# A change to a kernel

A Trainium2 kernel in raw Bass. Each change is traced through the code before it is run; then its result is given, and at the end why.

## The inputs

From the reference program:

~~~python
D_MODEL = 2048
BATCH = 1
SEQ = 256
DEPTH = 1
N_BRANCH = 4
BRANCH_W = 1024
POOL_W = BRANCH_W
POOL_WINDOWS = (2, 4, 8, 16)
POOL_GROUPS = len(POOL_WINDOWS)
POOL_GW = POOL_W // POOL_GROUPS
SGU_W = BRANCH_W
SGU_HEADS = 8
SGU_HD = SGU_W // SGU_HEADS
CHUNK = 128
N_Q_HEADS = 16
N_KV_HEADS = 2
Q_PER_KV = N_Q_HEADS // N_KV_HEADS
HEAD_DIM = 64
ATTN_W = N_Q_HEADS * HEAD_DIM
KV_W = N_KV_HEADS * HEAD_DIM
WINDOW = 128
BLOCK = 128
NUM_BUCKETS = 32
MAX_DISTANCE = 128
CONV_W = BRANCH_W
CONV_K = 31
ALPHA = (2 * DEPTH) ** 0.25
BETA = (8 * DEPTH) ** -0.25
LN_EPS = 1e-5
IN_SPLITS = (POOL_W, POOL_W,
             SGU_W, SGU_W, SGU_W,
             ATTN_W, KV_W, KV_W, ATTN_W,
             2 * CONV_W, CONV_W,
             N_BRANCH * D_MODEL)
D_IN = sum(IN_SPLITS)
SPLIT_POINTS = [int(p) for p in np.cumsum(IN_SPLITS)[:-1]]
MEM_LEN = 256
EPS = 1e-6
NEG = -1e30
BIG = 1e30
NSA_HEADS = 8
NSA_KV_HEADS = 2
NSA_GROUP = NSA_HEADS // NSA_KV_HEADS
NSA_DK = 128
def setup_inputs(seed=0):
    out = dict(first_inputs(seed))
    for name, value in second_inputs(seed + 1).items():
        if name != "x":
            out[name + "_2"] = value
    return out
def setup_inputs(seed=0):
    import zlib
    import numpy as np
    out = dict(_drawn_inputs(seed))
    spreads = {}
    factors = {'pool_scale': 5.426,
     'sgu_ln_g': 8.0,
     'sgu_ln_b': 8.0,
     'sgu_b': 4.556,
     'attn_sinks': 8.0,
     'rel_bias': 4.983,
     'conv_b': 8.0,
     'conv_ln_g': 6.306,
     'conv_ln_b': 6.868,
     'g_q_2': 3.012,
     'g_kc_2': 7.906,
     'g_ks_2': 5.666,
     'g_kw_2': 5.455,
     'b_gk_2': 3.682,
     'g_gla_out_2': 3.175,
     'g_cross_2': 8.0,
     'g_mem_2': 8.0,
     'g_cq_2': 8.0,
     'g_ck_2': 8.0,
     'g_ffn_2': 8.0}
    for name, (base, spread) in spreads.items():
        noise = np.random.default_rng([zlib.crc32(name.encode()), seed]).standard_normal(out[name].shape)
        drawn = base * np.exp(spread * noise) if base else spread * noise
        out[name] = jnp.asarray(drawn.astype(out[name].dtype))
    for name, factor in factors.items():
        out[name] = (out[name] * factor).astype(out[name].dtype)
    return out
~~~

## The kernel

This version passes the check below. Parts that the changes do not touch are left out, as marked.

~~~python
import math
from contextlib import ExitStack
import concourse.bass as bass
import numpy as np
from concourse import mybir
F32 = mybir.dt.float32
F32R = mybir.dt.float32r
BF16 = mybir.dt.bfloat16
ALU = mybir.AluOpType
ACT = mybir.ActivationFunctionType
AX = mybir.AxisListType.X
P = 128
NT = 2
D = 2048
# ... lines 15 to 25 left out
MADE = ((0, 3), (3, 5), (5, 7))
# ... lines 27 to 32 stand in the diff
    at, out = 0, {}
# ... lines 34 to 37 left out
PP, PP_N = offsets([("conv_w", 248), ("conv_b", 8), ("sgu_b", 8), ("g_mix", 16), ("g_mem", 16), ("g_cross", 16),
# ... lines 39 to 41 left out
CC, CC_N = offsets([("ident", 128), ("upper", 256), ("sel", 144), ("diag", 128), ("anyvis", 2), ("cmp", 240),
# ... lines 43 to 50 left out
S2 = dict(ql=(2584, 3096), kl=(3096, 3608), vl0=(3608, 4120), vl1=(4120, 4632), rl0=(4648, 5160), rl1=(5160, 5672),
          q0=(0, 512), q1=(512, 1024), kcvc=(1024, 1536), ksvs=(1536, 2048), kwvw=(2048, 2560))
FAR = [(1, 0), (2, 64), (3, 192)]
# ... lines 54 to 60 stand in the diff
        4600, 4601, 4602, 4614, 4802, 4814, 4901, 4902, 5000, 5001, 5301, 5302, 5314, 5400, 5414, 5500, 5702, 5714,
# ... lines 62 to 66 left out
    conv=[6802, 6814, 6814, 6900, 6900, 6901, 6901, 6902, 6902, 7002, 7102, 7202, 7302, 7402, 7502, 7702, 7814, 8000,
# ... lines 68 to 71 left out
        14614, 14814, 14914, 15014, 15114, 15202, 15414, 15602, 15614, 15914, 16002, 16002, 16202, 16202, 16400,
# ... lines 73 to 127 stand in the diff
        self.value = {x: i + 1 for i, x in enumerate(names)}
    def up(self, name):
        self.n += 1
        assert self.value[name] == self.n, (name, self.n)
        return self.sem, 1
    def at(self, name):
        return self.sem, self.value[name]
class Steps:
    def __init__(self, sem):
        self.sem, self.n = sem, 0
    def up(self):
        self.n += 1
        return self.sem, 1
    def last(self):
        return self.sem, self.n
# ... lines 143 to 145 left out
    def wait_ge(self, sem, value):
        if self.passed.get(sem.name, 0) < value:
            self.passed[sem.name] = value
            self.engine.wait_ge(sem, value)
class Ring:
    def __init__(self, tile, lo, n):
        self.tile, self.lo, self.n, self.next = tile, lo, n, 0
# ... lines 153 to 171 left out
    def __init__(self, name, w, n, kts, op, kind, dst=None, after=(), rows=False, k0=0, flip=False, index=0):
        self.name, self.w, self.n, self.kts, self.op, self.kind = name, w, n, kts, op, kind
        self.dst, self.after, self.rows, self.k0, self.flip, self.index = dst, after, rows, k0, flip, index
        self.per = w.shape[2]
        self.slot = None
class Operand:
    def __init__(self, hi, lo, ready):
        self.hi, self.lo, self.ready = hi, lo, ready
# ... lines 180 to 183 left out
def body(nc, dr, out, ctx):
    def sem(name):
        return ctx.enter_context(nc.semaphore(name))
# ... lines 187 to 202 left out
    def at(reg, shape, dt=F32, off=0):
        count[0] += 1
        return nc.alloc_sbuf_tensor_at(f"t{count[0]}_{reg}", [P] + list(shape), dt, offset=where[reg] + int(off))
# ... lines 206 to 211 left out
        lo, hi = PP[name]
        return pp[:, lo + a:(hi if b is None else lo + b)]
    def con(name, a=0, b=None):
        lo, hi = CC[name]
        return cc[:, lo + a:(hi if b is None else lo + b)]
    ident = con("ident")
    banks = [ctx.enter_context(nc.psum_tensor(f"ps{i}", [P, 512], F32)) for i in range(8)]
# ... lines 219 to 241 left out
    su = at("H2", [NT, 1024])
    sg = at("H3", [NT, 1024])
# ... lines 244 to 250 stand in the diff
    rows2 = at("R0", [2, 1024])
    merged = at("M0", [NT, D])
    G = at("W", [NT, 512])
    X = at("H0", [NT, D])
    memT32 = at("M0", [16, 256])
    mem_tok = at("H4", [NT, D])
# ... lines 257 to 291 left out
    csq = at("H2", [8, P])
    sums = at("H6", [2, 1024])
# ... lines 294 to 299 stand in the diff
    co = at("H3", [NT, 512])
# ... lines 301 to 308 left out
        made, o = {}, 0
# ... lines 310 to 322 left out
    def signals(thread, pe="", act="", dve=""):
        made = {}
        for engine, names in (("pe", pe), ("act", act), ("dve", dve)):
            names = names.split() if isinstance(names, str) else names
            if names:
                made[engine] = Marks(sem(f"s_{thread}_{engine}"), names)
        return made
    def turned(*keys):
        return [f"t{k}" for k in keys]
    def each(n, *names):
        return [f"{x}{i}" for i in range(n) for x in names]
    dve_step = Steps(sem("s_dve_step"))
# ... lines 335 to 343 left out
    sgu_s = signals("sgu", each(4, "mix"), "root", "var rows mask mix0 mix1 out0 mix2 mix3 out1")
    yb_s = signals("yb", turned(0, 2, 4, 6), turned(0, 2, 4, 6), turned(0, 2, 4, 6))
# ... lines 346 to 375 left out
    cr_s = signals("cr", "", "root", "var r")
    cross_s = [signals(f"cross{i}", "scores turned product", "exp out", "max sum copy") for i in range(4)]
# ... lines 378 to 385 stand in the diff
    x_s = signals("x", "", ["x0a"] + each(8, "x"), ["x0a"] + each(8, "x"))
    def operand(reg, kts, of, pick):
# ... lines 388 to 391 left out
    xop = operand("A", 16, lambda k: x_s, lambda k: f"x{k // 2}" if k else "x0a")
# ... lines 393 to 403 left out
    units = []
# ... lines 405 to 409 left out
    yc_turned, yd_turned = yc_s["pe"].at("t6"), yd_s["pe"].at("t6")
    def in1(name, kind, dst=None, after=(), index=0):
        lo, hi = S1[name]
# ... lines 413 to 446 left out
    def in2(name, n, kind, dst=None):
# ... lines 448 to 469 left out
    for n in range(11):
        unit(f"fg{n}", dr["w_gu"][n], 512, 16, fop, "fgate", index=n)
# ... lines 472 to 491 stand in the diff
                chunks.append((couples[i][k], at_c[k]))
                at_c[k] += 1
            else:
# ... lines 495 to 502 stand in the diff
# ... lines 503 to 535 left out
    hi = Marks(sem("s_hi"), [x for d in split_of for x in pieces(d)])
    lo = Marks(sem("s_lo"), [x for d in split_of for x in pieces(d)])
    OUT_ACT = dict(keep=1, silu=1, sigma=1, gate=1, mem=1, keep2=1, silu2=1, cq=1, fgate=1)
    OUT_DVE = dict(silu=1, glu=1, first=1, more=2, alpha=1, silu2=1, add=1, fgate=1, up=1, final=1)
    def outs_of(counts, once):
        names = []
        for name in sorted(ended, key=ended.get):
            u = of[name]
            for t in range(1 if u.kind in ("hid", "ga") else NT):
# ... lines 545 to 556 stand in the diff
        for x, y in (("P6", "U"), ("P7", "V"), ("P5", "V5")):
# ... lines 558 to 574 stand in the diff
    for i, pair_ in enumerate(couples):
        for u in pair_:
# ... lines 577 to 579 left out
    def emptied(name, t):
# ... lines 581 to 586 stand in the diff
    landed = {}
    for name in (["x0a"] + [f"x{g}" for g in range(8)] + "cc rel pp toep b conv_rows sgu_rows sgu_w pool_m pool_w x "
                 "mem memT ln_rows w2 gl".split()):
        landed[name] = sem(f"s_land_{name}")
    stored = sem("s_stored")
# ... lines 592 to 604 left out
        order = [x for x in units if x.kind in ("first", "more")]
# ... lines 606 to 612 left out
    te, se, ve = nc.tensor, nc.scalar, nc.vector
    def sync_program():
        sp = Engine(nc.sync)
        def load(name, dst, src):
            nc.sync.dma_start(dst, src).then_inc(landed[name], 16)
# ... lines 618 to 629 left out
        def others():
# ... lines 631 to 645 left out
            sp.wait_ge(*sgu_s["dve"].at("rows"))
            load("pool_m", pm[:], dr["pool_mat"])
            sp.wait_ge(*yb_s["pe"].at("t6"))
            load("pool_w", pw[:], dr["pool_w"])
            yield
            sp.wait_ge(*ya_s["pe"].at("t6"))
# ... lines 652 to 660 stand in the diff
            yield
            sp.wait_ge(*ended_mm("cv"))
# ... lines 663 to 721 left out
# ... lines 722 to 731 stand in the diff
# ... lines 732 to 745 left out
        def attend(sig, j, bank, nh, nk, scores, L, PT, values, after, reader="dve", copier="act"):
# ... lines 747 to 849 left out
        def pool():
            yield
# ... lines 852 to 858 stand in the diff
# ... lines 859 to 861 left out
                made.then_inc(*pool_s["pe"].up(f"mix{i}"))
# ... lines 863 to 882 left out
                yield from turns(mop_s, (4 * n, 4 * n + 2), pool, tiles_of(merged), [joined.at((f"b0{n}", 1, "sum"))])
# ... lines 884 to 1153 left out
        def ffn_norm():
            for n in range(5):
                yield
        background = Background("pe", dict(
            bias_table=bias_table(), attention_start=attention_start(), attention_part0=attention_part(0),
            attention_part1=attention_part(1), attention_end=attention_end(), conv=conv(), sgu=sgu(), pool=pool(),
            finish_one=finish_one(), mem_stats=mem_stats(), ln_one=ln_one(), nsa_prep=nsa_prep(), compress=compress(),
            gla=gla(), gla_ahead=gla_ahead(), gla_norms=gla_norms(), nsa_part0=nsa_part(0), nsa_part1=nsa_part(1),
# ... lines 1162 to 1172 stand in the diff
            u, c = chunks[d]
            h, l = whi[:, d % NH, :], wlo[:, d % NH, :]
            ps = [product_bank(u, t) for t in range(NT)]
            for k in range(2):
                kt, cols = 2 * c + k, slice(512 * k, 512 * k + 512)
                pe.wait_ge(*hi.at((d, k)))
# ... lines 1179 to 1209 left out
        def sum_bank(x):
            u = of.get(x[0])
            b = 2 * u.slot + x[1] if u else sevens[x[0]][x[1]]
# ... lines 1213 to 1219 stand in the diff
        def down(d):
            u, c = chunks[d]
            s = split_no[d] % NH
            pe.wait_ge(*lo.at((d, 1)))
            for j, (x, op, a, b, k) in enumerate(terms(d)):
                if op is S:
                    piece = next(i for i, y in enumerate(MADE) if a in range(*y))
# ... lines 1227 to 1235 stand in the diff
                    sum_at[x] = sum_bank(x)
# ... lines 1237 to 1276 left out
        for d in range(len(chunks)):
# ... lines 1278 to 1280 left out
            elif chunks[d][0].rows:
# ... lines 1282 to 1288 stand in the diff
            if d == 6:
                pe.wait_ge(landed["cc"], 16)
            background.serve(100 * d + 14)
    def scalar_program():
        act = Engine(se)
        def rounded(sig, kts, op, bank_of, scale=1.0, scales=None, after=lambda kt: []):
# ... lines 1295 to 1307 left out
        def copied(sig, kts, dst, bank_of, scale=1.0, after=()):
# ... lines 1309 to 1410 left out
        def pool():
            yield
# ... lines 1413 to 1419 stand in the diff
# ... lines 1420 to 1425 left out
        def finish_one():
# ... lines 1427 to 1458 left out
        def norm_root(sig, name, ring, n, rows=P):
# ... lines 1460 to 1655 left out
        def ffn_norm():
            for n in range(4):
                act.wait_ge(*joined.at((f"wc{n}", 1)))
                if n:
                    act.wait_ge(*fn_s["act"].at(f"sq{n - 1}"))
                for t in range(NT):
                    made = se.activation(G[:, t, :], X[:, t, n * 512:(n + 1) * 512], ACT.Square,
                                         accum_out=xst[:, t, n:n + 1, 0])
                made.then_inc(*fn_s["act"].up(f"sq{n}"))
# ... lines 1665 to 1670 stand in the diff
            yield
            act.wait_ge(*made_s["dve"].at("feed sums"))
# ... lines 1673 to 1682 stand in the diff
        def down_in():
            for i, (a, b) in enumerate(MADE):
                yield
                yield
                yield
                act.wait_ge(*made_s["dve"].at(f"sums{i}"))
                se.activation(S[0][:, a:b], S32[1][:, a:b], ACT.Copy).then_inc(*made_s["act"].up(f"hi{i}"))
                yield
                yield
        def down_out():
            for i in (11, 12):
                act.wait_ge(*over(i, "P1"))
                act.wait_ge(*(made_s["dve"].at("12U 11") if i == 12 else z_s["pe"].at("t42")))
                se.activation(G[:, 0, :], banks[sevens[i]["P1"]][:], ACT.Copy).then_inc(*made_s["act"].up(f"P1 {i}"))
                for j in range(8):
                    yield
        c1, c2, c3, cm, cl, cg_ring, ck, ca, cb, cn = rings()
        background = Background("act", dict(
            bias_table=bias_table(), attention_start=attention_start(), attention_part0=attention_part(0),
            attention_part1=attention_part(1), attention_end=attention_end(), conv=conv(), sgu=sgu(), pool=pool(),
            finish_one=finish_one(), mem_stats=mem_stats(), ln_one=ln_one(), nsa_prep=nsa_prep(), compress=compress(),
# ... lines 1704 to 1710 stand in the diff
                return
            n, k = width(d), split_no[d]
            if k >= NH:
                act.wait_ge(*mm.at((split_of[k - NH], 1)))
            if d < EARLY:
                split_early(d, 0)
                split_early(d, 1)
                return
            if part(d) in (1, 2):
                act.wait_ge(*summed.at((u.index, c, ("T1 T3", "T2 T4")[part(d) - 1])))
            else:
                act.wait_ge(*landed_raw(d))
            se.activation(whi[:, k % NH, 0:n], raw_of(d)[:, 0:n], ACT.Copy).then_inc(*hi.up((d, 1)))
# ... lines 1724 to 1726 left out
        def split_early(d, k):
            p = slice(512 * k, 512 * k + 512)
            act.wait_ge(early_landed[d][k], 16)
            se.activation(whi[:, d % NH, p], raw[:, d, p], ACT.Copy).then_inc(*hi.up((d, k)))
        def evacuate(u, t):
            ps, name = banks[2 * u.slot + t], u.name
# ... lines 1733 to 1738 stand in the diff
                d = u.dst(t)
                made = se.activation(d, ps[:, 0:u.n], ACT.Copy)
# ... lines 1741 to 1797 left out
    def vector_program():
        dve = Engine(ve)
        def rest(sig, kts, op, bank_of, scale=1.0, scales=None):
# ... lines 1801 to 2403 left out
        def ffn_norm():
            yield from idle(4)
            r = keepers[:, 6:8]
            dve.wait_ge(*fn_s["act"].at("sq3"))
            ve.tensor_reduce(r, xst[:, :, :, 0], AX, ALU.add).then_inc(*dve_step.up())
            dve.wait_ge(*dve_step.last())
            ve.tensor_scalar(r, r, 1.0 / D, None, ALU.mult).then_inc(*dve_step.up())
            dve.wait_ge(*dve_step.last())
            root(fn_s, RMS_EPS, "var", "root", "r", r)
            dve.wait_ge(*fn_s["dve"].at("r"))
            ve.tensor_scalar(half[:, 0:2], r, 0.5, None, ALU.mult).then_inc(*dve_step.up())
# ... lines 2415 to 2420 stand in the diff
            dve.wait_ge(*fop_s["dve"].at("t14"))
            ve.tensor_tensor(whole[:].rearrange("p c (k t) n -> p (c k) (t n)", k=2), fop.hi[:, 12:16, :].bitcast(F32),
                             fop.lo[:, 12:16, :].bitcast(F32), ALU.add).then_inc(*dve_step.up())
            yield
            dve.wait_ge(*dve_step.last())
            ve.tensor_tensor(s[:, :, 0, :], a21, a22, ALU.add).then_inc(*dve_step.up())
            ve.tensor_tensor(s[:, :, 2, :], a11, a21, ALU.subtract)
            yield
            dve.wait_ge(*dve_step.last())
            ve.tensor_tensor(s[:, :, 1, :], s[:, :, 0, :], a11, ALU.subtract).then_inc(*dve_step.up())
            dve.wait_ge(*dve_step.last())
            ve.tensor_tensor(s[:, :, 3, :], a12, s[:, :, 1, :], ALU.subtract).then_inc(*made_s["dve"].up("feed sums"))
            yield
            yield
# ... lines 2435 to 2443 stand in the diff
                        dve.wait_ge(*made_s["dve"].at(f"{x} {i}"))
                    ve.tensor_tensor(out, a, b, ALU.add).then_inc(*made_s["dve"].up(f"{name} {i}"))
# ... lines 2446 to 2453 stand in the diff
                add("W", u12, u12, p5, "V")
                add("V5", u22, v, p5)
                yield
        def down_in():
            for i, (a, b) in enumerate(MADE):
                k = slice(2 * a, 2 * b)
                whole, s = S32[0][:, a:b], S32[1][:, a:b]
# ... lines 2461 to 2515 left out
        background = Background("dve", dict(
            bias_table=bias_table(), attention_start=attention_start(), attention_part0=attention_part(0),
            attention_part1=attention_part(1), attention_end=attention_end(), conv=conv(), sgu=sgu(), pool=pool(),
            finish_one=finish_one(), mem_stats=mem_stats(), ln_one=ln_one(), nsa_prep=nsa_prep(), compress=compress(),
# ... lines 2520 to 2526 stand in the diff
                return
            n, k = width(d), split_no[d]
            if d < EARLY:
                split_early(d, 0)
                split_early(d, 1)
                return
            if part(d) == 0:
                sums_of(d)
            dve.wait_ge(*hi.at((d, 1)))
            ve.tensor_tensor(wlo[:, k % NH, 0:n], raw_of(d)[:, 0:n], whi[:, k % NH, 0:n].bitcast(F32),
                             ALU.subtract).then_inc(*lo.up((d, 1)))
# ... lines 2538 to 2556 left out
        def split_x(name, a, b):
            dve.wait_ge(*x_s["act"].at(name))
            ve.scalar_tensor_tensor(out=xop.lo[:, a:b, :], in0=X32[:, a:b, :], scalar=1.0,
                                    in1=xop.hi[:, a:b, :].bitcast(F32), op0=ALU.mult,
                                    op1=ALU.subtract).then_inc(*x_s["dve"].up(name))
        def split_early(d, k):
            p = slice(512 * k, 512 * k + 512)
            dve.wait_ge(*hi.at((d, k)))
# ... lines 2565 to 2582 stand in the diff
            elif u.kind == "glu":
                d = u.dst(t)
                dve.wait_ge(*ended_mm(name, t))
                dve.wait_ge(*kept.at(("dg" + name[2], t)))
# ... lines 2587 to 2592 stand in the diff
                made = ve.scalar_tensor_tensor(out=d, in0=g, scalar=1.0, in1=ps[:], op0=ALU.add, op1=ALU.mult)
                if u.kind == "more":
                    made.then_inc(*joined.up((name, t)))
                    dve.wait_ge(*joined.at((name, t)))
                    ve.tensor_tensor(m, m, g, ALU.add).then_inc(*joined.up((name, t, "sum")))
# ... lines 2598 to 2672 left out
    up = np.ones((P, 256))
# ... lines 2674 to 2713 left out
    arrays, dr = {}, {}
# ... lines 2715 to 2717 left out
        return nc.dram_tensor(name, a.shape, mybir.dt.from_np(a.dtype), kind="ExternalInput").ap()
    def pack(name, blocks, per):
        flat, spans, off = [], [], 0
# ... lines 2721 to 2731 left out
    wide = [k for k in S1 if k != "kv"]
# ... lines 2733 to 2755 left out
    def rows(v, n=P):
# ... lines 2757 to 2790 left out
~~~

## The check

Each version is built for the chip and then run in the instruction-level simulator with its race detector on. The run must end, and the outputs must be finite and agree with the reference within bounds. A version can fail by a data race, a semaphore race, a deadlock, NaN or inf, wrong values, a read of memory that it has not written, or a refusal by the build. The simulator fills memory that was never written with NaN and refuses most reads of bytes that still belong to an earlier tile.

## Change 1, to the kernel above

~~~diff
--- before.py
+++ after.py
@@ -27,6 +27,8 @@
 FEED = ("aaaaab0b3b1b20b312ab",) + ("aaaa0b3a1b20b3b1b2ab",) * 9 + ("a" * 8 + "b" * 8,)
 DOWN = ("aaaaaa" "03b1a2b" "03b1a2b" "03b1a2b" "03b1a2b" "03b1a2b" "03b1a2b" "ababaabb",
         "aaa" "03a1b2a" "03b1a2b" "03a1b2a" "03b1a2b" "03a1b2a" "03b1a2b" "03a1b2a" "bbbabb")
+FRONT = ("aaaa0b3a1b20b3b1b2ab",) * 7
+FRONTS = range(13, 13 + len(FRONT))
 MIXED = [i for i, order in enumerate(FEED) if "0" in order]
 SLOPES = [2.0 ** -(h + 1) for h in range(8)]
 def offsets(sizes):
@@ -54,7 +56,7 @@
 CLOSE = [(C, s, 384 + 32 * s * (s - 1) + C * 16 * s) for s in range(1, 4) for C in range(4)]
 GLA_BANKS = ((4,), (5, 4))
 AT = dict(
-    loads=[1501, 1701, 1702, 1714, 1800, 6714, 15202, 18501, 26414, 27700, 28901, 35702, 41214, 46902],
+    loads=[1501, 1701, 1702, 1714, 1800, 6714, 15202, 18501, 30214, 30414, 38314, 38502, 44014, 49702],
     bias_table=[1400, 1500, 1501],
     attention_start=[1114, 1300, 1301, 1301, 1302, 1302, 1314, 2001, 2002, 2002, 2014],
     attention_part0=[2100, 2101, 2314, 2400, 2414, 3514, 3700, 3701, 3914, 4001, 4014, 4100, 4114, 4200, 4414, 4501,
@@ -73,55 +75,57 @@
         16400, 16401],
     sgu=[15202, 15602, 15814, 15914, 16002, 16102, 16202, 17914, 18000, 18001, 18002, 18014, 18100, 18101, 18102,
         18114, 18200, 18302, 18314, 18314, 18401, 18401, 18500, 18500, 18501],
-    pool=[25914, 26014, 26100, 26100, 26101, 26101, 26102, 26102, 26114, 26200, 26201, 26201, 26202, 26202, 26214,
-        26214, 26300, 26314, 26400, 26400, 26401, 26401, 26402, 26402, 26414],
-    finish_one=[35114, 35200, 35200, 35201, 35201, 35202, 35202, 35214, 35214, 35300, 35300, 35301, 35700, 35701,
-        35701, 35702],
-    mem_stats=[36002, 36102, 36114, 36202, 36301, 36414, 36502, 36514, 36602, 36802, 37002],
-    ln_one=[37214, 37214, 37914, 38714, 38714, 38714, 38914, 39014, 39102, 39114, 39114, 39200, 39200, 39214, 39314,
-        39414, 39500, 39500, 39501, 39501, 39602, 39702, 39802, 39814, 39814, 39900, 39900, 39914, 40014, 40114,
-        40200, 40200, 40201, 40201],
-    nsa_prep=[45400, 45400, 45414, 45600, 45602, 45614, 45801, 45914, 46214, 46600, 46902, 46914, 47001, 47102, 47114,
-        47114, 47200, 47201, 47301, 47302],
-    compress=[46902, 46914, 46914, 47001, 47001, 48614, 49414, 49600, 49614, 49700, 49702, 50000, 50101, 50102, 50314,
-        50400, 50401, 50801, 50802, 50902, 50914, 51014, 51014, 51102, 51102, 51114, 51114, 51201, 51201, 51202,
-        51202, 51302, 51302, 51314, 51314, 51401, 51401, 51402, 51414, 51501, 51700, 51701, 51701, 51702, 51702,
-        51714, 51901, 52101, 52102, 52102, 52114],
-    gla=[41301, 41302, 41400, 41401, 41401, 41402, 41414, 41701, 41901, 41902, 41902, 41914, 41914, 42000, 42000,
-        42001, 42101, 42102, 42102, 42114, 42401, 42402, 42602, 42900, 43200, 43201, 43414, 43800, 44114, 44200,
-        44302, 44314, 44400, 44401, 44602, 44914, 44914, 45014, 45514, 45901, 45902, 45914, 46214, 46600, 46902,
-        46914, 47102, 47114, 47200, 47201, 47302, 47314, 49414, 49614, 49700, 49714, 50001, 50814, 51001, 51002,
-        51002, 51014, 51014, 51102, 51201, 51302, 51314, 51314, 51400],
-    gla_ahead=[42114, 42402, 42614, 42901, 43201, 43414, 43800, 44200, 44401, 44602, 44914, 45014, 45914, 46214,
-        46600, 46914],
-    gla_norms=[44114, 44302, 44314, 45514, 45901, 45902, 46902, 47102, 47114, 47314, 47502, 47601],
-    nsa_part0=[47302, 47314, 47514, 47600, 47601, 47602, 47701, 47702, 48002, 48014, 48100, 48101, 48114, 48214,
-        48402, 48414, 48501, 48502, 48502, 48514, 48714, 48902, 48914, 49200, 49201, 49600, 49601, 49602, 49614,
-        49614, 49700, 50014, 50100, 50214, 50314, 50314, 50400, 50501, 50502, 50614, 50714],
-    nsa_part1=[47302, 47314, 47514, 47600, 47601, 47602, 47701, 47702, 48014, 48100, 48102, 48114, 48114, 48214,
-        48501, 48502, 48514, 48614, 49200, 49201, 49600, 49601, 49602, 49614, 49614, 49700, 50014, 50100, 50214,
-        50314, 50314, 50400, 50502, 50514, 50614, 50714],
-    cross_in=[52902, 52914, 52914, 53000, 53302, 53314, 53314, 53400, 53702, 53714, 53714, 53800, 54214, 54300, 54300,
-        54301],
-    cross_norm=[52814, 53214, 53614, 54014, 54014],
-    cross_q=[54814, 54820, 54820, 54821],
-    cross_rms=[54814, 54822],
-    cross0=[54821, 54823, 54826, 54827, 54828, 54829],
-    cross1=[54822, 54824, 54827, 54828, 54830, 54831],
-    cross2=[54822, 54824, 54829, 54830, 54832, 54835],
-    cross3=[54823, 54825, 54831, 54832, 54834, 54836],
-    cross_out=[54833, 54834, 54901, 54902],
-    ffn_in=[55202, 55214, 55302, 55314, 55402, 55414, 55502, 55514, 55614, 55700, 55802, 55814, 55914, 56000, 56101,
-        56102, 58002, 58014, 58202, 58214, 60002, 60014, 60202, 60214, 62002, 62014, 62202, 62214, 64002, 64014,
-        64202, 64214, 66002, 66014, 66202, 66214, 68002, 68014, 68202, 68214, 70002, 70014, 70202, 70214, 72002,
-        72014, 72202, 72214, 74002, 74014, 74202, 74214, 75902, 75914, 76002, 76014, 77302, 77314, 77402, 77414],
-    ffn_norm=[55200, 55300, 55501, 55700, 55700],
-    feed_in=[56200, 56202, 56214, 56300, 56314],
-    feed_out=[57414, 57414, 59414, 59414, 61414, 61414, 63414, 63414, 65414, 65414, 67414, 67414, 69414, 69414, 71414,
-        71414, 73414, 73414, 75414, 75414],
-    down_in=[77314, 77414, 77514, 77600, 77614, 78214, 78414, 78614, 78800, 78914, 79614, 79814, 80014, 80200, 80314],
-    down_out=[82014, 82014, 82114, 82114, 82214, 82214, 82314, 82314, 88014, 88014, 88014, 88114, 88114, 88114, 88214,
-        88214])
+    pool=[26414, 26514, 26600, 26600, 26601, 26601, 26602, 26602, 26614, 26700, 26701, 26701, 26702, 26702, 26714,
+        26714, 26800, 29214, 29300, 29301, 29301, 29302, 29302, 29314],
+    finish_one=[37914, 38000, 38000, 38001, 38001, 38002, 38002, 38014, 38201, 38202, 38202, 38214, 38500, 38501,
+        38501, 38502],
+    mem_stats=[38802, 38902, 38914, 39002, 39101, 39214, 39302, 39314, 39402, 39602, 39802],
+    ln_one=[40014, 40014, 40714, 41514, 41514, 41514, 41714, 41814, 41902, 41914, 41914, 42000, 42000, 42014, 42114,
+        42214, 42300, 42300, 42301, 42301, 42402, 42502, 42602, 42614, 42614, 42700, 42700, 42714, 42814, 42914,
+        43000, 43000, 43001, 43001],
+    nsa_prep=[48200, 48200, 48214, 48400, 48402, 48414, 48601, 48714, 49014, 49400, 49702, 49714, 49801, 49902, 49914,
+        49914, 50000, 50001, 50101, 50102],
+    compress=[49702, 49714, 49714, 49801, 49801, 51414, 52214, 52400, 52414, 52500, 52502, 52800, 52901, 52902, 53114,
+        53200, 53201, 53601, 53602, 53702, 53714, 53814, 53814, 53902, 53902, 53914, 53914, 54001, 54001, 54002,
+        54002, 54102, 54102, 54114, 54114, 54201, 54201, 54202, 54214, 54301, 54500, 54501, 54501, 54502, 54502,
+        54514, 54701, 54901, 54902, 54902, 54914],
+    gla=[44101, 44102, 44200, 44201, 44201, 44202, 44214, 44501, 44701, 44702, 44702, 44714, 44714, 44800, 44800,
+        44801, 44901, 44902, 44902, 44914, 45201, 45202, 45402, 45700, 46000, 46001, 46214, 46600, 46914, 47000,
+        47102, 47114, 47200, 47201, 47402, 47714, 47714, 47814, 48314, 48701, 48702, 48714, 49014, 49400, 49702,
+        49714, 49902, 49914, 50000, 50001, 50102, 50114, 52214, 52414, 52500, 52514, 52801, 53614, 53801, 53802,
+        53802, 53814, 53814, 53902, 54001, 54102, 54114, 54114, 54200],
+    gla_ahead=[44914, 45202, 45414, 45701, 46001, 46214, 46600, 47000, 47201, 47402, 47714, 47814, 48714, 49014,
+        49400, 49714],
+    gla_norms=[46914, 47102, 47114, 48314, 48701, 48702, 49702, 49902, 49914, 50114, 50302, 50401],
+    nsa_part0=[50102, 50114, 50314, 50400, 50401, 50402, 50501, 50502, 50802, 50814, 50900, 50901, 50914, 51014,
+        51202, 51214, 51301, 51302, 51302, 51314, 51514, 51702, 51714, 52000, 52001, 52400, 52401, 52402, 52414,
+        52414, 52500, 52814, 52900, 53014, 53114, 53114, 53200, 53301, 53302, 53414, 53514],
+    nsa_part1=[50102, 50114, 50314, 50400, 50401, 50402, 50501, 50502, 50814, 50900, 50902, 50914, 50914, 51014,
+        51301, 51302, 51314, 51414, 52000, 52001, 52400, 52401, 52402, 52414, 52414, 52500, 52814, 52900, 53014,
+        53114, 53114, 53200, 53302, 53314, 53414, 53514],
+    cross_in=[55702, 55714, 55714, 55800, 56102, 56114, 56114, 56200, 56502, 56514, 56514, 56600, 57014, 57100, 57100,
+        57101],
+    cross_norm=[55614, 56014, 56414, 56814, 56814],
+    cross_q=[57614, 57620, 57620, 57621],
+    cross_rms=[57614, 57622],
+    cross0=[57621, 57623, 57626, 57627, 57628, 57629],
+    cross1=[57622, 57624, 57627, 57628, 57630, 57631],
+    cross2=[57622, 57624, 57629, 57630, 57632, 57635],
+    cross3=[57623, 57625, 57631, 57632, 57634, 57636],
+    cross_out=[57633, 57634, 57701, 57702],
+    ffn_in=[58002, 58014, 58102, 58114, 58202, 58214, 58302, 58314, 58414, 58500, 58602, 58614, 58714, 58800, 58901,
+        58902, 60802, 60814, 61002, 61014, 62802, 62814, 63002, 63014, 64802, 64814, 65002, 65014, 66802, 66814,
+        67002, 67014, 68802, 68814, 69002, 69014, 70802, 70814, 71002, 71014, 72802, 72814, 73002, 73014, 74802,
+        74814, 75002, 75014, 76802, 76814, 77002, 77014, 78702, 78714, 78802, 78814, 80102, 80114, 80202, 80214],
+    ffn_norm=[58000, 58100, 58301, 58500, 58500],
+    front_in=[18700, 18714, 18814, 18900, 18914],
+    front_out=[22114, 22114, 24114, 24114, 26114, 26114, 28914, 28914, 31714, 31714, 34514, 34514, 37314, 37314],
+    feed_in=[59000, 59002, 59014, 59100, 59114],
+    feed_out=[60214, 60214, 62214, 62214, 64214, 64214, 66214, 66214, 68214, 68214, 70214, 70214, 72214, 72214, 74214,
+        74214, 76214, 76214, 78214, 78214],
+    down_in=[80114, 80214, 80314, 80400, 80414, 81014, 81214, 81414, 81600, 81714, 82414, 82614, 82814, 83000, 83114],
+    down_out=[84814, 84814, 84914, 84914, 85014, 85014, 85114, 85114, 90814, 90814, 90814, 90914, 90914, 90914, 91014,
+        91014])
 class Marks:
     def __init__(self, sem, names):
         self.sem, self.n = sem, 0
@@ -244,7 +248,7 @@
     wsT = at("H4", [8, P])
     pa = at("H5", [NT, 1024])
     pg = at("H1", [NT, 1024])
-    mixT = at("H2", [8, 256])
+    mixT = at("H6", [8, 256])
     pw = at("H4", [8, 256])
     py = at("H0", [NT, 1024])
     pm = at("R0", [NT, 4, 256])
@@ -294,6 +298,9 @@
     R32 = [at("M1", [2, 4, P]), at("R0", [2, 4, P], off=4096)]
     R = [at("M1", [2, 4, P], F32R), at("R0", [2, 4, P], F32R, 4096)]
     cross_sums = [at("M0", [NT, 512], off=4096), at("R0", [NT, 512])]
+    front_sums = [at("H2", [2, 512], off=4096 * t) for t in range(NT)]
+    X32s = [at("H3", [2, 4, P], off=4096 * i) for i in range(2)]
+    XS = [at("H3", [2, 4, P], F32R, 4096 * i) for i in range(2)]
     S32 = [at("A", [7, 4, P], off=14336 * i) for i in range(2)]
     S = [at("A", [7, 4, P], F32R, 14336 * i) for i in range(2)]
     cqT = at("M0", [NT, 512], off=4096)
@@ -378,8 +385,9 @@
     coop_s = signals("coop", turned(0, 2), turned(0, 2), turned(0, 2))
     fop_s = signals("fop", turned(*range(0, 16, 2)), turned(*range(0, 16, 2)), turned(*range(0, 16, 2)))
     z_s = signals("z", turned(*range(0, 44, 2)), turned(*range(0, 44, 2)), turned(*range(0, 44, 2)))
-    made_s = signals("made", "", ["feed hi"] + [f"P1 {i}" for i in MIXED] + each(len(MADE), "hi")
-                     + ["P1 11", "P1 12"], ["feed sums", "feed lo"]
+    made_s = signals("made", "", ["front hi"] + [f"P1 {i}" for i in FRONTS] + ["feed hi"] + [f"P1 {i}" for i in MIXED] + each(len(MADE), "hi")
+                     + ["P1 11", "P1 12"], ["front sums", "front lo"]
+                     + [f"{x} {i}" for i in FRONTS for x in "U V W V5 C0 C1 C2 C3".split()] + ["feed sums", "feed lo"]
                      + [f"{x} {i}" for i in MIXED for x in "U V W V5 C0 C1 C2 C3".split()] + each(len(MADE), "sums", "lo")
                      + [f"{x} {i}" for i in (11, 12) for x in "11 U V 12U 21 12 V5 22".split()])
     fn_s = signals("fn", "", each(4, "sq") + ["root"], "var r half")
@@ -472,20 +480,29 @@
         unit(f"fu{n}", dr["w_gu"][11 + n], 512, 16, fop, "up", index=n)
     for n in range(4):
         unit(f"fd{n}", dr["w_down"][n], 512, 44, Z, "final", index=n)
-    chunks, of, wide = [], {}, 0
-    for u in units:
-        of[u.name] = u
-        u.slot = (wide + (not u.rows)) % 2
-        wide += not u.rows
-        assert u.kts % u.per == 0 and u.per * u.n <= 1024, u.name
-        if u.kind not in ("fgate", "up", "final"):
-            chunks += [(u, c) for c in range(u.kts // u.per)]
+    of = {u.name: u for u in units}
+    assert all(u.kts % u.per == 0 and u.per * u.n <= 1024 for u in units)
     couples = [(of[f"fg{i}"], of[f"fu{i}"]) for i in range(11)] + [(of[f"fd{i}"], of[f"fd{i + 1}"]) for i in (0, 2)]
-    for i, order in enumerate(FEED + DOWN):
+    couples += [(of[x], of[y]) for x, y in (("g32", "g33"), ("a0", "a1"), ("ag0", "ag1"), ("g10", "g11"),
+                                            ("g12", "g13"), ("g00", "g01"), ("g02", "g03"))]
+    sides = [i % 2 for i in range(13)] + [1, 0, 1, 1, 1, 1, 1]
+    paired = {u.name: (i, j) for i, pair_ in enumerate(couples) for j, u in enumerate(pair_)}
+    chunks, wide = [], 0
+    order_of = [x.name for x in units]
+    for one, other in (("b32", "ag1"), ("b33", "b32")):
+        order_of.remove(one)
+        order_of.insert(order_of.index(other) + 1, one)
+    for i in (1, 0):
+        for n in (0, 2):
+            order_of.remove(f"b{i}{n}")
+            order_of.insert(order_of.index(f"g{i}{n + 1}") + 1, f"b{i}{n}")
+    def couple(i):
+        order = (FEED + DOWN + FRONT)[i]
         mixes, q = order.count("0"), {x: -1 for x in "0123"}
-        at_c = [mixes if i > 10 else 0] * 2
+        late = i not in (11, 12)
+        at_c = [0 if late else mixes] * 2
         for k, u in enumerate(couples[i]):
-            u.slot = 2 * (i % 2) + k
+            u.slot = 2 * sides[i] + k
         for x in order:
             if x in "ab":
                 k = "ab".index(x)
@@ -495,8 +512,29 @@
                 q[x] += 1
                 of[f"mix{i}.{q[x]}.{x}"] = u = Unit(f"mix{i}.{q[x]}.{x}", couples[i][x == "3"].w, 512, 2,
                                                     couples[i][0].op, "mix", index=i)
-                chunks.append((u, q[x] + (6 if i < 11 else 0)))
-        assert at_c == [couples[i][0].kts // 2 - (mixes if i < 11 else 0)] * 2, at_c
+                chunks.append((u, q[x] + (6 if late else 0)))
+        assert at_c == [couples[i][0].kts // 2 - (mixes if late else 0)] * 2, at_c
+    for name in order_of:
+        u = of[name]
+        if name not in paired:
+            u.slot = (wide + (not u.rows)) % 2
+            wide += not u.rows
+            chunks += [(u, c) for c in range(u.kts // u.per)]
+        elif paired[name][1] == 0:
+            couple(paired[name][0])
+    def sum_of(i, t, j):
+        if i < 13:
+            return cross_sums[t][:, j, :]
+        u = couples[i][j]
+        return front_sums[t][:, j, :] if u.kind == "gate" else u.dst(t)
+    def cross_free(i):
+        if i in MIXED:
+            return [joined.at((f"fu{i - 1}", 1))] if i > MIXED[0] else []
+        name = couples[i][0].name
+        if name[0] == "a":
+            return [yd_turned]
+        return [yb_s["pe"].at("t6") if name == "g32" else
+                joined.at((dict(g10="b33", g12="b11", g00="b13", g02="b01")[name], 1, "sum"))]
     def part(d):
         return int(chunks[d][0].name[-1]) if chunks[d][0].kind == "mix" else None
     load_of = [d for d in range(len(chunks)) if part(d) not in (1, 2)]
@@ -545,12 +583,12 @@
                 n = counts.get(u.kind, 0) or (once and u.kind in ("hid", "ga"))
                 names += [(name, t), (name, t, "sum")][:n]
         return names
-    kept = Marks(sem("s_kept"), outs_of(OUT_ACT, 1))
+    kept = Marks(sem("s_kept"), [x for x in outs_of(OUT_ACT, 1) if x[0] not in ("a0", "a1")])
     last = len(chunks) - 1
     joined = Marks(sem("s_joined"), outs_of(OUT_DVE, 0)[:-1] + [("fd3", 0.5), ("fd3", 1)])
     summed = Marks(sem("s_summed"), [(chunks[d][0].index, chunks[d][1], x) for d in split_of if part(d) == 0
                                      for x in ("T1 T3", "T2 T4")])
-    sevens = {i: dict(zip(("P6", "P1", "P7", "P5"), range(4 * ((i + 1) % 2), 8))) for i in MIXED + [11, 12]}
+    sevens = {i: dict(zip(("P6", "P1", "P7", "P5"), range(4 * (1 - sides[i]), 8))) for i in MIXED + [11, 12, *FRONTS]}
     read_last = {}
     for i in sevens:
         read_last[i, "P1"] = made_s["act"].at(f"P1 {i}")
@@ -558,17 +596,18 @@
             read_last[i, x] = made_s["dve"].at(f"{y} {i}")
     def terms(d):
         u, c = chunks[d]
-        i = u.index
+        i = u.index if u.kind == "mix" else None
         if part(d) is None:
             return [((u.name, t), u.op, 2 * c + k, t, k) for t in range(NT) for k in range(2)]
         n0, n1 = (x.name for x in couples[i])
-        W, e = (S, c) if i > 10 else (R, c - 6)
+        W, e = (S, c) if i in (11, 12) else (XS if i in FRONTS else R, c - 6)
         return {0: [((i, "P1"), u.op, 2 * c, 0, 0), ((n0, 0), u.op, 2 * c + 1, 0, 1)], 3: [((n1, 0), W, e, 3, 0)],
                 1: [((i, "P5"), W, e, 0, 0), ((i, "P7"), W, e, 2, 1)],
                 2: [((i, "P6"), W, e, 1, 0), ((n0, 1), u.op, 2 * c + 1, 1, 1)]}[part(d)]
-    down_from = min(d for d in range(len(chunks)) if chunks[d][0].kind == "fgate")
+    def coupled(d):
+        return chunks[d][0].kind == "mix" or chunks[d][0].name in paired
     opens, closes = {}, {}
-    for d in range(down_from, len(chunks)):
+    for d in filter(coupled, range(len(chunks))):
         for j, x in enumerate(terms(d)):
             opens.setdefault(x[0], (d, j))
             closes[x[0]] = d, j
@@ -581,6 +620,8 @@
         u = of[name]
         if u.kind in ("hid", "ga"):
             return kept.at((name, 0))
+        if name in paired and paired[name][0] in FRONTS:
+            return made_s["dve"].at(f"C{2 * paired[name][1] + t} {paired[name][0]}")
         return joined.at((name, t)) if u.kind in OUT_DVE else kept.at((name, t))
     raw_landed = [sem(f"s_raw{i}") for i in range(NR)]
     early_landed = [[sem(f"s_early{d}{k}") for k in range(2)] for d in range(EARLY)]
@@ -652,9 +693,10 @@
             load("x", X[:], dr["x"])
             yield
             sp.wait_ge(*pool_s["pe"].at("out3"))
+            load("mem", mem_tok[:], dr["mem"])
+            yield
+            sp.wait_ge(*joined.at(("b03", 1, "sum")))
             load("ln_rows", lnrow2[:], dr["ln"])
-            yield
-            load("mem", mem_tok[:], dr["mem"])
             yield
             sp.wait_ge(*mop_s["pe"].at("t14"))
             load("memT", memT32[:], dr["memT"])
@@ -722,10 +764,14 @@
         nc.sync.wait_ge(stored, 16 * (NT * 4 + 1))
     def tensor_program():
         pe = Engine(te)
-        free = {}
+        free, filled = {}, {}
+        def drained(x):
+            return emptied(*x) if x[0] in of else read_last[x]
         def take(b):
             if b in free:
                 pe.wait_ge(*free[b])
+            if b in filled:
+                pe.wait_ge(*drained(filled.pop(b)))
             return banks[b]
         def turns(sig, kts, pool, src, after, reader="dve"):
             for j, kt in enumerate(kts):
@@ -852,7 +898,7 @@
             for i in range(4):
                 ps = take(4 + i)
                 pe.wait_ge(landed["pool_m"], 16)
-                pe.wait_ge(*kept.at(("a1", 1)))
+                pe.wait_ge(*made_s["dve"].at(f"C3 {paired['a1'][0]}"))
                 for k in range(2):
                     ct, o = 2 * i + k, 256 * k
                     te.matmul(ps[:, o:o + 256], pa[:, 0, ct * P:(ct + 1) * P], pm[:, 0, ct // 2, :], start=True,
@@ -1162,11 +1208,10 @@
             cross_in=cross_in(), cross_norm=cross_norm(), cross_q=cross_q(), cross_rms=cross_rms(), cross0=cross(0),
             cross1=cross(1), cross2=cross(2), cross3=cross(3), cross_out=cross_out(), ffn_in=ffn_in(),
             ffn_norm=ffn_norm()))
-        filled = {}
         def product_bank(u, t):
             b = 2 * u.slot + t
             if b in filled and filled[b][0] != u.name:
-                pe.wait_ge(*emptied(*filled[b]))
+                pe.wait_ge(*drained(filled[b]))
             filled[b] = u.name, t
             return banks[b]
         def early(d):
@@ -1213,7 +1258,7 @@
             if b in free:
                 pe.wait_ge(*free[b])
             if b in filled:
-                pe.wait_ge(*(emptied(*filled[b]) if filled[b][0] in of else read_last[filled[b]]))
+                pe.wait_ge(*drained(filled[b]))
             filled[b] = x
             return banks[b]
         sum_at = {}
@@ -1227,9 +1272,11 @@
                     pe.wait_ge(*made_s["dve"].at(f"lo{piece}"))
                 elif op is R:
                     pe.wait_ge(*made_s["dve"].at("feed lo"))
+                elif op is XS:
+                    pe.wait_ge(*made_s["dve"].at("front lo"))
                 else:
                     pe.wait_ge(*op.ready[a])
-                oh_, ol_ = ([y[:, a, b, :] for y in op] if op is S or op is R else
+                oh_, ol_ = ([y[:, a, b, :] for y in op] if isinstance(op, list) else
                             [y[:, a, b * P:(b + 1) * P] for y in (op.hi, op.lo)])
                 first, final = opens[x] == (d, j), closes[x] == (d, j)
                 if first:
@@ -1282,7 +1329,7 @@
                 compressed(d)
             elif chunks[d][0].flip:
                 flipped(d)
-            elif d >= down_from:
+            elif coupled(d):
                 down(d)
             else:
                 product(d)
@@ -1413,7 +1460,6 @@
             for i in range(4):
                 yield
                 act.wait_ge(*pool_s["pe"].at(f"mix{i}"))
-                act.wait_ge(*yb_s["pe"].at("t6"))
                 se.activation(mixT[:, 2 * i:2 * i + 2, :].rearrange("p a n -> p (a n)"), banks[4 + i][:],
                               ACT.Copy).then_inc(*pool_s["act"].up(f"mix{i}"))
                 yield
@@ -1665,6 +1711,14 @@
                 yield
             root(fn_s, "var", "root", keepers[:, 6:8])
             yield
+        def front_in():
+            yield
+            yield
+            yield
+            act.wait_ge(*made_s["dve"].at("front sums"))
+            se.activation(XS[0][:], X32s[1][:], ACT.Copy).then_inc(*made_s["act"].up("front hi"))
+            yield
+            yield
         def feed_in():
             yield
             yield
@@ -1673,10 +1727,12 @@
             se.activation(R[0][:], R32[1][:], ACT.Copy).then_inc(*made_s["act"].up("feed hi"))
             yield
             yield
-        def feed_out():
-            for i in MIXED:
+        def couple_out(these):
+            for i in these:
                 act.wait_ge(*over(i, "P1"))
-                se.activation(cross_sums[0][:, 0, :], banks[sevens[i]["P1"]][:], ACT.Copy).then_inc(
+                for x in cross_free(i):
+                    act.wait_ge(*x)
+                se.activation(sum_of(i, 0, 0), banks[sevens[i]["P1"]][:], ACT.Copy).then_inc(
                     *made_s["act"].up(f"P1 {i}"))
                 yield
                 yield
@@ -1704,7 +1760,8 @@
             gla=gla(), gla_ahead=gla_ahead(), gla_norms=gla_norms(), nsa_part0=nsa_part(0), nsa_part1=nsa_part(1),
             cross_in=cross_in(), cross_norm=cross_norm(), cross_q=cross_q(), cross_rms=cross_rms(), cross0=cross(0),
             cross1=cross(1), cross2=cross(2), cross3=cross(3), cross_out=cross_out(), ffn_in=ffn_in(),
-            ffn_norm=ffn_norm(), feed_in=feed_in(), feed_out=feed_out(), down_in=down_in(), down_out=down_out()))
+            ffn_norm=ffn_norm(), front_in=front_in(), front_out=couple_out(FRONTS), feed_in=feed_in(),
+            feed_out=couple_out(MIXED), down_in=down_in(), down_out=down_out()))
         def split(d):
             u, c = chunks[d]
             if u.rows:
@@ -1733,6 +1790,17 @@
             if u.kind not in OUT_ACT and u.kind not in ("hid", "ga"):
                 return
             act.wait_ge(*(ended_mm(name) if u.kind in ("hid", "ga") else ended_mm(name, t)))
+            if u.name in paired and paired[u.name][0] in FRONTS:
+                i, j = paired[u.name]
+                if u.kind == "keep":
+                    return
+                act.wait_ge(*made_s["dve"].at(f"C{2 * j + t} {i}"))
+                if u.kind == "silu":
+                    act.wait_ge(*joined.at(("ag0", t) if j else ("b31", 1, "sum")))
+                made = se.activation(sum_of(i, t, j) if u.kind == "gate" else G[:, t, :], sum_of(i, t, j), ACT.Tanh,
+                                     scale=0.5)
+                made.then_inc(*kept.up((name, t)))
+                return
             for x in u.after:
                 act.wait_ge(*x)
             if u.kind == "keep":
@@ -2415,6 +2483,27 @@
             dve.wait_ge(*dve_step.last())
             ve.tensor_tensor(half[:, 2:4], r, half[:, 0:2], ALU.mult).then_inc(*fn_s["dve"].up("half"))
             yield
+        def front_in():
+            whole, s = X32s[0], X32s[1]
+            a11, a21, a12, a22 = (whole[:, :, j, :] for j in range(4))
+            dve.wait_ge(*x_s["dve"].at("x7"))
+            dve.wait_ge(*sgu_s["dve"].at("out1"))
+            ve.tensor_tensor(whole[:].rearrange("p c (k t) n -> p (c k) (t n)", k=2), xop.hi[:, 12:16, :].bitcast(F32),
+                             xop.lo[:, 12:16, :].bitcast(F32), ALU.add).then_inc(*dve_step.up())
+            yield
+            dve.wait_ge(*dve_step.last())
+            ve.tensor_tensor(s[:, :, 0, :], a21, a22, ALU.add).then_inc(*dve_step.up())
+            ve.tensor_tensor(s[:, :, 2, :], a11, a21, ALU.subtract)
+            yield
+            dve.wait_ge(*dve_step.last())
+            ve.tensor_tensor(s[:, :, 1, :], s[:, :, 0, :], a11, ALU.subtract).then_inc(*dve_step.up())
+            dve.wait_ge(*dve_step.last())
+            ve.tensor_tensor(s[:, :, 3, :], a12, s[:, :, 1, :], ALU.subtract).then_inc(*made_s["dve"].up("front sums"))
+            yield
+            yield
+            dve.wait_ge(*made_s["act"].at("front hi"))
+            ve.tensor_tensor(XS[1][:], s[:], XS[0][:].bitcast(F32), ALU.subtract).then_inc(*made_s["dve"].up("front lo"))
+            yield
         def feed_in():
             whole, s = R32[0], R32[1]
             a11, a21, a12, a22 = (whole[:, :, j, :] for j in range(4))
@@ -2435,9 +2524,9 @@
             dve.wait_ge(*made_s["act"].at("feed hi"))
             ve.tensor_tensor(R[1][:], s[:], R[0][:].bitcast(F32), ALU.subtract).then_inc(*made_s["dve"].up("feed lo"))
             yield
-        def feed_out():
-            for i in MIXED:
-                (one, u12), (v, u22) = ([x[:, j, :] for j in range(2)] for x in cross_sums)
+        def couple_out(these):
+            for i in these:
+                one, u12, v, u22 = (sum_of(i, t, j) for t in range(NT) for j in range(2))
                 p6, p7, p5 = (banks[sevens[i][x]][:] for x in ("P6", "P7", "P5"))
                 def add(name, out, a, b, *after):
                     for x in after:
@@ -2446,8 +2535,8 @@
                 for x in ("P6", "P7", "P5"):
                     dve.wait_ge(*over(i, x))
                 dve.wait_ge(*made_s["act"].at(f"P1 {i}"))
-                if i > MIXED[0]:
-                    dve.wait_ge(*joined.at((f"fu{i - 1}", 1)))
+                for x in cross_free(i):
+                    dve.wait_ge(*x)
                 add("U", u12, one, p6)
                 add("V", v, u12, p7, "U")
                 yield
@@ -2520,7 +2609,8 @@
             gla=gla(), gla_ahead=gla_ahead(), gla_norms=gla_norms(), nsa_part0=nsa_part(0), nsa_part1=nsa_part(1),
             cross_in=cross_in(), cross_norm=cross_norm(), cross_q=cross_q(), cross_rms=cross_rms(), cross0=cross(0),
             cross1=cross(1), cross2=cross(2), cross3=cross(3), cross_out=cross_out(), ffn_in=ffn_in(),
-            ffn_norm=ffn_norm(), feed_in=feed_in(), feed_out=feed_out(), down_in=down_in(), down_out=down_out()))
+            ffn_norm=ffn_norm(), front_in=front_in(), front_out=couple_out(FRONTS), feed_in=feed_in(),
+            feed_out=couple_out(MIXED), down_in=down_in(), down_out=down_out()))
         def split(d):
             u, c = chunks[d]
             if u.rows:
@@ -2565,18 +2655,25 @@
             h, l = whi[:, d % NH, p], wlo[:, d % NH, p]
             ve.tensor_tensor(l, raw[:, d, p], h.bitcast(F32), ALU.subtract).then_inc(*lo.up((d, k)))
         def gather(u):
-            j = 1 if u.kind == "up" else 0
-            dve.wait_ge(*made_s["dve"].at(f"V5 {u.index}"))
+            i, j = paired[u.name]
+            dve.wait_ge(*made_s["dve"].at(f"V5 {i}"))
             for t in range(NT):
                 dve.wait_ge(*ended_mm(u.name, t))
-                d = cross_sums[t][:, j, :]
+                d = sum_of(i, t, j)
                 ve.tensor_tensor(d, d, banks[2 * u.slot + t][:], ALU.add).then_inc(
-                    *made_s["dve"].up(f"C{2 * j + t} {u.index}"))
+                    *made_s["dve"].up(f"C{2 * j + t} {i}"))
         def evacuate(u, t):
             ps, name, g = banks[2 * u.slot + t], u.name, G[:, t, :]
+            front = name in paired and paired[name][0] in FRONTS
+            if front and t == 0:
+                gather(u)
             if u.kind not in OUT_DVE:
                 return
-            if u.kind in ("silu", "silu2"):
+            if front:
+                d = u.dst(t)
+                dve.wait_ge(*kept.at((name, t)))
+                made = ve.scalar_tensor_tensor(out=d, in0=g, scalar=1.0, in1=d, op0=ALU.add, op1=ALU.mult)
+            elif u.kind in ("silu", "silu2"):
                 d = u.dst(t)
                 dve.wait_ge(*kept.at((name, t)))
                 made = ve.scalar_tensor_tensor(out=d, in0=d, scalar=1.0, in1=ps[:], op0=ALU.add, op1=ALU.mult)
@@ -2587,6 +2684,9 @@
                 made = ve.scalar_tensor_tensor(out=d, in0=d, scalar=1.0, in1=ps[:], op0=ALU.add, op1=ALU.mult)
             elif u.kind in ("first", "more"):
                 m = merged[:, t, u.index * 512:(u.index + 1) * 512]
+                gate = paired.get("g" + name[1:])
+                if gate:
+                    g = sum_of(gate[0], t, gate[1])
                 d = m if u.kind == "first" else g
                 dve.wait_ge(*ended_mm(name, t))
                 dve.wait_ge(*kept.at(("g" + name[1:], t)))
~~~

### Trace

1. Hunks in order.
 - `FRONT`, `FRONTS` add seven 20-step orders, indices 13 to 19.
 - `AT` moves service times and adds `front_in`, `front_out`.
 - `mixT` goes from H2 to H6. `front_sums` enters H2, and `X32s`/`XS` enter H3.
 - `made_s` gains names.
 - The chunk builder reorders the `b` units and assigns `sides`. `sum_of` and `cross_free` are new.
 - `kept` loses `a0`, `a1`. `sevens`, `terms`, `coupled` and `emptied` are widened.
 - The `mem` and `ln_rows` loads swap. `take` and `sum_bank` use `drained`.
 - Pool waits change. `couple_out`, `gather` and both `evacuate` functions are generalised.

2. Counts. `aaaa0b3a1b20b3b1b2ab` has a at 0-3, 7, 18 and b at 5, 9, 12, 14, 16, 19, six each. The 0s are at 4, 11, the 3s at 6, 13, the 1s at 8, 15 and the 2s at 10, 17. With `late` true, `at_c` starts at 0 and ends at 6. A couple has 16 // 2 = 8 chunks per unit, and 8 - 2 = 6, so the assert holds. Each couple gives 20 chunks instead of 16. Seven couples add 28, which matches 35702 becoming 38502.

3. Does `terms` index the right weights? A mix takes c = q + 6, so 6 and 7, and e = c - 6 = 0 or 1. `XS` is [2, 4, P], and e, a stay inside it. `u.index` of a gate is its column index, and `i = u.index if u.kind == "mix" else None` keeps it from being mistaken for a couple. Closed.

4. Space. `front_sums[t]` is 2*512*4 = 4096 bytes at 0 and 4096, the 8192 bytes that `su` has in H2. `X32s` is 2*4*128*4 = 4096 bytes, twice, matching `sg` in H3. `mixT` is 8*256*4 = 8192 bytes, the size of `sums` in H6.

5. `front_in` on five services. DVE writes `whole`, then s0 and s2, then s1 and s3 with `front sums`. The fourth service is empty and the fifth subtracts. ACT spends three services and on the fourth waits `front sums`, copies `X32s[1]` into `XS[0]`, and signals `front hi`. `XS[0]` overwrites `whole`. The last readers of `whole` are DVE instructions up to s3. s2 has no increment of its own, but s3 is issued later, and its completion count is what ACT waits on. The Trainium skill (VectorE) gives a pipeline flush in which the next op does not start until the pipe empties, so s2 has finished before s3. `XS[1]` then replaces s in place after `front hi`. PE waits `front lo`. The reads of `xop` come after `x7`.

6. H3 held `sg`; DVE waits `sgu_s["dve"].at("out1")`. H2 held `su`; couple 13 waits `yb_s["pe"].at("t6")` in both ACT and DVE. Other tenants of H3 and H6 are in left-out lines.

7. Timeline. Work backwards from finish_one: the old last merge falls just before 35700, so the new last `b03` chunk is about 383. Four chunks each for `b02` and `b03` put couple 19 at 356-375. Its last 2, position 17, is chunk 373, and the table serves 37314. Couple 16 is then 272-291, couple 15 244-263, and couple 13 204-223, served at 289, 261 and 221. Unit a closes at position 18, after that service.

8. Deadlock question: ACT's `evacuate` for g32 waits `C0 13`, which needs `V5 13`, which needs `P1 13` from ACT's background. `P1` is served at 221, before a closes at 222. DVE serves U, V, W, V5 at 221 and then runs `gather` at evacuation. The Marks order U V W V5 C0..C3 is kept, since a closes before b and `gather` does t 0, 1.

9. Couple 14 writes into `u.dst(t)`. ACT waits `yd_turned`, then writes P1 there. `keep` returns with no `kept` signal, and `kept` drops those names. PE pool waits `C3` of a1's couple, the last `gather` into `pa`. That count covers all earlier C values.

10. Couple 15, silu. DVE adds into d. ACT waits `C{2*j + t}`, waits `("b31", 1, "sum")` for j = 0 or `("ag0", t)` for j = 1, and writes tanh into G. DVE waits `kept` and forms (g+1)*d in place. G reuse by ag1 is held by ag0's `joined`, raised by the very instruction that read G.

11. Gates. tanh is in place in `front_sums`, then `b` units read g = `sum_of(gate...)`, write d = g and add to m. The next couple overwrites the sums: g10 waits b33's sum, g12 b11's, g00 b13's, g02 b01's, each at t = 1. With the new order g10, g11, b10, b11, g12... each is the last reader, and `joined` is raised in order, so no earlier count can stand in.

12. PSUM. Side 1 couples use slots 2, 3, banks 4-7, and sevens 0-3. Couple 14 is the reverse. 13 to 14: product banks 0-3 of couple 14 were sevens of 13, and `sum_bank` waits `drained`, hence `read_last`, or `free`. Couple 14's sevens in 4-7 wait on `C` marks via `emptied`. After couple 16, `b10` and `b11` take banks 0-3 by `product_bank`, and `drained(filled[b])` handles the tuple (16, "P1").

13. Pool takes banks 4-7 at 264-268, after couple 15 ends at 263. `take` waits and pops `filled`. Couple 16 opens banks 4-7 through `sum_bank`, which also waits `free[b]`, so popping loses nothing there. `product_bank` ignores `free`, but unpaired units use slots 0 and 1 only. Pool's second part, 292-293, falls between couple 16's end (291) and couple 17's start at 300.

14. Would `take` during a live couple wait on its own future? `ffn_in` at 608-610 overlaps couple 1 (605 on). Its products are in 4-7, and banks 2 and 3 (P7, P5) open only at 613. Which banks that ring uses is left out. If it stays on the old couple's drained banks, the waits are already met.

15. The act pool wait on `yb` t6 went with H2. `mixT` in H6 no longer needs it. `mem` into H4 still waits `out3`, after the last read of `pw`. `ln_rows` waits b03's sum and is served at 38314, the chunk where b03 ends, so SP's weight queue does not block what b03 needs.

16. Weighing. No printed line gives a race or a cycle. The riskiest new access is the overwrite of `front_sums` by `P1` of the next couple, closed by `cross_free`. What remains open is the unseen tenancy of H3 and H6 and the hidden background lengths (pool has 24 services instead of 25). The seven-product form adds some rounding, with split operands as in the feed. The forecast is a pass.

Verdict before the run: it passes the check (chance of passing: 77 in 100).

### Result

The version deadlocked.

~~~text
DeadlockException: Deadlock detected!
simulate(): machine quiescent with 41 timeline(s) still parked — deadlock:
  core 0 I-15260: parked on SemWait { wait: SyncWait { sync_type: semaphore, id: 208, ant_name: Some("s_mm"), wait_mode: sem_ge_imm, wait_value: Some(579), wait_reg: None }, receive_overhead_ns: 4 }
  core 0 I-19259: parked on SemWait { wait: SyncWait { sync_type: semaphore, id: 209, ant_name: Some("s_hi"), wait_mode: sem_ge_imm, wait_value: Some(315), wait_reg: None }, receive_overhead_ns: 7 }
  core 0 I-6179: parked on SemWait { wait: SyncWait { sync_type: semaphore, id: 133, ant_name: Some("s_ya_dve"), wait_mode: sem_ge_imm, wait_value: Some(4), wait_reg: None }, receive_overhead_ns: 29 }
[cut]
~~~

## Trying a fix

The printed part of the message, which is cut, names three waits: `s_mm` at 579, `s_hi` at 315 and `s_ya_dve` at 4. The root is `s_ya_dve`: its fourth count is likely DVE's `t6` of the pool output, the signals of `ya_s` being left out. The other two fit ACT and DVE queued behind a stopped PE. The old `pool` row has 25 services, 17 up to 26300 and 8 from 26314. The new one has the same 17 up to 26800 but only 7 from 29214, because the doubled 26400 became a single 29300. A generator advances once per service, so its last part is never issued, and that part likely holds `t6` on DVE. Step 16 counted 24 against 25 but left it open. Restoring the second 29300 supplies the part in its old rhythm. The other shifted rows, `loads` and `finish_one` included, keep their counts.

~~~diff
--- before.py
+++ after.py
@@ -77,5 +77,5 @@
         18114, 18200, 18302, 18314, 18314, 18401, 18401, 18500, 18500, 18501],
     pool=[26414, 26514, 26600, 26600, 26601, 26601, 26602, 26602, 26614, 26700, 26701, 26701, 26702, 26702, 26714,
-        26714, 26800, 29214, 29300, 29301, 29301, 29302, 29302, 29314],
+        26714, 26800, 29214, 29300, 29300, 29301, 29301, 29302, 29302, 29314],
     finish_one=[37914, 38000, 38000, 38001, 38001, 38002, 38002, 38014, 38201, 38202, 38202, 38214, 38500, 38501,
         38501, 38502],
~~~

With 25 services the three pool generators reach the parts that the old table reached, and the last one, at 29314, comes before couple 17 opens its banks at chunk 300 and before `b00` reads the pool output. No space changes. The remaining risk is a second fault that the early stop hid: an unseen tenant of H3 or H6, the in-place gate sums, or a later bank wait. The count is firm, those lines are not. Chance of passing: 77 in 100.

The patched version passed the check.

The patched version passed, so the missing service was the fault, and nothing that it hid failed this check; it was not run on a chip. The patch cures the fault, adds no wait and gives up no part of the change. That the last part is "never issued", and that it holds `t6` on DVE, rests on left-out lines. The passing run does not show which of the three `pool` programs lost its tail.

## Why change 1 failed

The rule is one service per generator segment. It is read from printed programs: `feed_in` has five services in `AT` and five `yield` lines in both its ACT and its DVE program. Before the change the `pool` row reached every increment that a wait needed, since that version passed; the full `pool` programs are not printed.

A chip would likely be harmed too: the Trainium skill's page on debugging hangs names unsatisfiable semaphore waits as a usual cause.

The trace in hindsight. Step 16 went wrong. It wrote "pool has 24 services instead of 25", filed this under "hidden background lengths" and still forecast a pass.

The printed diff was enough to doubt that. `finish_one` was retimed too and keeps its 16 entries. In ACT's `pool` the one line removed is `act.wait_ge(*yb_s["pe"].at("t6"))`, with the `yield` lines around it kept. Nothing printed made a generator shorter, so unless the old list held a spare entry, the lost service had to cost a segment. Step 13 placed pool's second part at chunks 292 and 293 without counting its services.

Step 5 also rests too much on the VectorE flush. The same Trainium skill page says that it is not a data-visibility fence. What helps the third sum there is the later VectorE instruction whose completion ACT awaits. The patched version has those lines unchanged.

To carry over. When a change retimes hand-written service lists for generators, count the entries of each list before and after. A count that falls while no `yield` is removed leaves a tail unissued, along with the increments that others wait for, unless the old list held a spare entry.
